# Decoder layer with causal attention, memory attention, gated spatial mixing and normalisation

A Trainium2 kernel in Tile, and a series of changes to it. Each change is traced through the code, then its result is given.

The sync queue streams weight chunks into SBUF, and `split` turns the operands of the projection, stream, branch and output products into a rounded F32R part (scalar engine) and a remainder (vector engine), so that the tensor engine sums three partial products in two or three matmuls. Two generators share the tensor engine: `classic` walks 160 half-chunk steps of projections, attention, gating and branch products, and `s_stream` walks 112 steps of a seven-product block multiplication for eight weight units. `plan` fixes how many stream steps follow each classic step, while `late` and `pending` delay evacuations, stores and the stages of attention heads. Results pass between the two through DRAM tiles such as `gl_d` and `va_d`, and PSUM is shared out as three `acc`, three `sps` and two `aux` banks. Tile accesses and slot releases give all the ordering between engines; the tail multiplies the merged activations by `w_o`, adds the residual and normalises each token tile.

## The inputs

The reference program's inputs, by name, type and shape:

~~~text
x: float32 [1, 256, 2048]
mem: float32 [1, 256, 2048]
w_in: float32 [2048, 15360]
w_mem_k: float32 [2048, 1024]
w_mem_v: float32 [2048, 1024]
w_s: float32 [8, 128, 128]
b_s: float32 [8, 128]
ln_v_g: float32 [1024]
ln_v_b: float32 [1024]
w_branch_attn: float32 [1024, 2048]
w_branch_sgu: float32 [1024, 2048]
w_branch_mem: float32 [1024, 2048]
w_out: float32 [2048, 2048]
ln_g: float32 [2048]
ln_b: float32 [2048]
~~~

## The kernel

This version passes the check below.

~~~python
from contextlib import ExitStack
import concourse.bass as bass
import concourse.tile as tile
from concourse import mybir
from concourse.masks import make_identity
from concourse._compat import with_exitstack
F32 = mybir.dt.float32
F32R = mybir.dt.float32r
AF = mybir.ActivationFunctionType
ALU = mybir.AluOpType
AX = mybir.AxisListType
P = 128
D = 2048
S = 256
W = 1024
KT = D // P
NH = 8
MH = 4
ALPHA = 2.0 ** 0.25
EPS = 1e-5
MASKED = -3.0e38
@with_exitstack
def decoder_layer(ctx, tc, xT, memT, x_tok, w_st, w_mv, w_mk, w_zc, w_qc, w_za, w_qk, w_ug, w_zg,
                  w_br, w_o, w_sT, sgu_bc, ln_g, ln_b, out):
    nc = tc.nc
    const = ctx.enter_context(tc.tile_pool(name="const", bufs=1))
    big = ctx.enter_context(tc.tile_pool(name="big", bufs=1))
    wts = ctx.enter_context(tc.tile_pool(name="wts", bufs=1))
    work = ctx.enter_context(tc.tile_pool(name="work", bufs=2))
    dram = ctx.enter_context(tc.tile_pool(name="dram", bufs=1, space=bass.MemoryType.DRAM))
    psum = ctx.enter_context(tc.tile_pool(name="psum", bufs=1, space=bass.MemoryType.PSUM))
    def w1(name, shape=(P, S)):
        return work.tile(list(shape), F32, tag="w1", name=name, bufs=8)
    def w2(name, shape=(P, 512)):
        return work.tile(list(shape), F32, tag="w2", name=name, bufs=6)
    def snap(name, shape=(P, 512)):
        return work.tile(list(shape), F32, tag="snap", name=name, bufs=5)
    def spill(name, shape, dt=F32):
        return dram.tile(list(shape), dt, tag=name, name=name)
    def new_acc(name):
        return psum.tile([P, 512], F32, tag="acc", name=name, bufs=3)
    def new_sps(name):
        return psum.tile([P, 512], F32, tag="sps", name=name, bufs=3)
    def new_aux(name, shape):
        return psum.tile(list(shape), F32, tag="aux", name=name, bufs=2)
    def split(hi, lo, v):
        nc.scalar.activation(hi, v, AF.Copy)
        nc.vector.tensor_tensor(lo, v, hi.bitcast(F32), op=ALU.subtract)
    late, pending = [], []
    def step(run):
        old = late[:]
        del late[:]
        run()
        for fn in old:
            fn()
    def tick():
        for item in list(pending):
            item.pop(0)()
            if not item:
                pending.remove(item)
    def flush():
        while late:
            step(lambda: None)
        while pending:
            tick()
    chunks, held_at = [], {}
    raw, ready, act_raw = {}, [], {}
    ptr = {"load": 0, "half": 0}
    hold = {}
    loaded = {}
    riders = {}
    def load_chunk(i):
        if 0 < i < 20:
            with tc.issue_after(loaded[i - 1].ins):
                load_one(i)
        else:
            load_one(i)
        for fn in riders.pop(i, ()):
            with tc.issue_after(loaded[i].ins):
                fn()
    def load_one(i):
        if i % 3 == 2 and i < 16 or i >= OUT and (i - OUT) % 3 == 2:
            t = big.tile([P, 2, 1024], F32, tag="vg", name=f"raw{i}")
        else:
            t = wts.tile([P, 2, 1024], F32, tag="raw", name=f"raw{i}", bufs=2)
        raw[i] = t
        if i < 8:
            a = w2(f"mraw{i}", (P, 2, S))
            act_raw[i] = a
            if i == 0:
                for kk in range(2):
                    nc.sync.dma_start(a[:, kk], memT[:, kk])
                    for c in (slice(0, 512), slice(512, 1024)):
                        loaded[i] = nc.sync.dma_start(t[:, kk, c], chunks[i][:, kk, c])
                return
            nc.sync.dma_start(a, memT[:, 2 * i:2 * i + 2, :])
        for h in range(2) if i < 4 else (slice(0, 2),):
            loaded[i] = nc.sync.dma_start(t[:, h], chunks[i][:, h])
    def room_after(i):
        return i - 3 if i <= 16 or i >= OUT + 2 else i - 2
    def load_after(c):
        while ptr["load"] < len(chunks) and room_after(ptr["load"]) <= c:
            ptr["load"] += 1
            load_chunk(ptr["load"] - 1)
    def prep_half():
        i, h = divmod(ptr["half"], 2)
        ptr["half"] += 1
        if i in held_at:
            hi, lo = held_at[i](h)
            split(hi, lo, raw[i][:, h].rearrange("p (k c) -> p k c", c=S))
        else:
            hi = wts.tile([P, 1024], F32R, tag="hi", name=f"hi{i}_{h}", bufs=3)
            lo = wts.tile([P, 1024], F32R, tag="lo", name=f"lo{i}_{h}", bufs=3)
            n = 512 if i == 0 else 1024
            for c in range(0, 1024, n):
                split(hi[:, c:c + n], lo[:, c:c + n], raw[i][:, h, c:c + n])
            ready.append((hi, lo))
        if h == 1:
            del raw[i]
            load_after(i)
    def c_half(ahead=2):
        while len(ready) < ahead + 1 and ptr["half"] < 2 * len(chunks):
            prep_half()
        return ready.pop(0)
    for w in (w_mv, w_mk, w_zc, w_qc):
        chunks += [w[j] for j in range(8)]
    chunks += [w_za[j] for j in range(3)]
    chunks += [w_br[2 * 8 + j] for j in range(8)]
    chunks += [w_za[j] for j in range(3, 8)]
    chunks += [w_qk[j] for j in range(16)]
    chunks += [w_ug[j] for j in range(3)]
    chunks += [w_br[j] for j in range(8)]
    chunks += [w_ug[j] for j in range(3, 8)]
    chunks += [w_zg[j] for j in range(8)]
    chunks += [w_br[8 + j] for j in range(8)]
    def held(i, kh):
        def dst(h):
            k0 = 8 * kh + 4 * h
            if not hold:
                hold[0] = big.tile([P, KT, 2 * S], F32R, tag="hl", name="hold")
                hold[1] = [wts.tile([P, 4, 2 * S], F32R, tag=("rA", "rB")[q % 2], name=f"hold{q}",
                                    bufs=(2, 4)[q % 2]) for q in range(4)]
            t = hold[0][:, k0:k0 + 4] if i == 0 else hold[1][k0 // 4]
            return t[:, :, 0:S], t[:, :, S:2 * S]
        return dst
    OUT = len(chunks)
    for j in range(16):
        chunks.append(w_o[j])
        if j in (4, 7, 10, 13):
            held_at[len(chunks) - 1] = held(*divmod((4, 7, 10, 13).index(j), 2))
    chunks = [c.rearrange("p (h f) -> p h f", h=2) for c in chunks]
    def channels_mm(ps, x, hi, lo, first, last):
        nc.tensor.matmul(ps, hi, x, start=first, stop=False)
        return nc.tensor.matmul(ps[:, S:2 * S], lo, x[:, 0:S], start=False, stop=last)
    def channel_tile(xs, name, fin):
        ps = new_acc(name)
        for h in range(2):
            hi, lo = c_half()
            for k in range(8):
                c = slice(k * P, (k + 1) * P)
                channels_mm(ps, xs(8 * h + k), hi[:, c], lo[:, c], h == 0 and k == 0, h == 1 and k == 7)
            if h == 1:
                def done():
                    fin(ps)
                    tick()
                late.append(done)
            yield
    def joined(out_ap, ps, name):
        lo = w1(f"{name}l")
        nc.scalar.activation(lo, ps[:, S:2 * S], AF.Copy)
        nc.vector.tensor_tensor(out_ap, ps[:, 0:S], lo, op=ALU.add)
    def rstd_of(mv, n, name):
        v = work.tile([P, n], F32, tag="rs_v", name=f"{name}v")
        r = work.tile([P, n], F32, tag="rs_r", name=f"{name}r")
        t = work.tile([P, n], F32, tag="rs_t", name=f"{name}t")
        nc.vector.tensor_scalar(v, mv[:, :, 1], EPS, None, op0=ALU.add)
        nc.scalar.activation(r, v, AF.Sqrt)
        nc.vector.reciprocal(r, r)
        nc.vector.tensor_tensor(t, r, r, op=ALU.mult)
        nc.vector.tensor_tensor(t, t, v, op=ALU.mult)
        nc.vector.tensor_scalar(t, t, -0.5, 1.5, op0=ALU.mult, op1=ALU.add)
        nc.vector.tensor_tensor(r, r, t, op=ALU.mult)
        return r
    zero = const.tile([P, P], F32, name="zero")
    nc.vector.memset(zero, 0.0)
    warm = new_aux("warm", (P, P))
    for i in range(8):
        nc.tensor.matmul(warm, zero, zero, start=True, stop=True)
    ident = const.tile([P, P], F32, name="ident")
    make_identity(nc, ident)
    mask = const.tile([P, 384], F32, name="mask")
    nc.gpsimd.memset(mask, 0.0)
    for c0 in (0, 256):
        nc.gpsimd.affine_select(out=mask[:, c0:c0 + P], in_=mask[:, c0:c0 + P], compare_op=ALU.is_ge,
                                fill=MASKED, base=0, pattern=[[-1, P]], channel_multiplier=1)
    xhl = big.tile([P, KT, 2 * S], F32R, tag="hl", name="xhl")
    xT_v = xT.rearrange("p (f g k) s -> g p f k s", f=2, g=2)
    xhl_v = xhl.rearrange("p (f g k) s -> g p f k s", f=2, g=2)
    xf_d = {(f, g): spill(f"xf{f}_{g}", (P, 4, 2 * P)) for f in (1, 2, 3, 4) for g in range(2)}
    def x_stages():
        X, F = {}, {}
        def load(g):
            def go():
                X[g] = wts.tile([P, 2, 4, S], F32, tag="rB", name=f"X{g}", bufs=4)
                nc.sync.dma_start(X[g], xT_v[g])
            return go
        def parts(g, f):
            return lambda: split(xhl_v[g][:, f, :, 0:S], xhl_v[g][:, f, :, S:2 * S], X[g][:, f])
        def sums(g):
            def go():
                F[g] = [snap(f"F{g}{i}", (P, 4, P)) for i in range(4)]
                a11, a12 = (X[g][:, f, :, 0:P] for f in range(2))
                a21, a22 = (X[g][:, f, :, P:S] for f in range(2))
                s1, s2, s3, s4 = F[g]
                nc.vector.tensor_tensor(s1, a21, a22, op=ALU.add)
                nc.vector.tensor_tensor(s2, s1, a11, op=ALU.subtract)
                nc.vector.tensor_tensor(s3, a11, a21, op=ALU.subtract)
                nc.vector.tensor_tensor(s4, a12, s2, op=ALU.subtract)
            return go
        def sum_parts(g, i):
            def go():
                t = wts.tile([P, 4, 2 * P], F32R, tag="xsf", name=f"xw{g}{i}", bufs=3)
                split(t[:, :, 0:P], t[:, :, P:2 * P], F[g][i])
                late.append(lambda: nc.sync.dma_start(xf_d[i + 1, g], t.bitcast(F32)))
            return go
        return ([load(0), load(1)], [fn for g in range(2) for fn in
                                     [parts(g, 0), parts(g, 1), sums(g)] + [sum_parts(g, i) for i in range(4)]])
    x_loads, x_work = x_stages()
    UNITS = 8
    PRODUCTS = ("M1", "M5", "M6", "M3", "M7", "M4", "M2")
    FORM = {"M5": 1, "M6": 2, "M3": 4, "M7": 3}
    rt, shl, xsf, sp = {}, {}, {}, {}
    def s_load(u, blk, h):
        if u >= UNITS:
            return
        tag, bufs = ("rA", 2) if blk == 0 else ("rB", 4)
        t = wts.tile([P, 2048], F32, tag=tag, name=f"b{blk}_{u}_{h}", bufs=bufs)
        nc.sync.dma_start(t, w_st[u, blk, h])
        rt[u, blk, h] = t
    B11, B12, B22, B21 = range(4)
    def s_sum(s):
        u, r = divmod(s, 14)
        if u >= UNITS:
            return
        p, h = divmod(r, 2)
        other = {"M5": B12, "M6": B22, "M4": B21}.get(PRODUCTS[p])
        if other is not None:
            o = rt[u, B11, h]
            nc.vector.tensor_tensor(o, rt[u, other, h], o, op=ALU.subtract)
    def s_prep(s):
        u, r = divmod(s, 14)
        if u >= UNITS:
            return
        p, h = divmod(r, 2)
        p = PRODUCTS[p]
        if p in FORM:
            t = wts.tile([P, 4, 2 * P], F32R, tag="xsf", name=f"xf{s}", bufs=3)
            nc.sync.dma_start(t.bitcast(F32), xf_d[FORM[p], h])
            xsf[s] = t
        b = lambda blk: rt[u, blk, h]
        sub = lambda o, x, y: nc.vector.tensor_tensor(o, x, y, op=ALU.subtract)
        src = {"M1": B11, "M5": B11, "M6": B11, "M4": B11, "M3": B22, "M7": B12, "M2": B21}[p]
        hi = wts.tile([P, 2048], F32R, tag="shl", name=f"sh{s}", bufs=4)
        lo = wts.tile([P, 2048], F32R, tag="shl", name=f"sl{s}", bufs=4)
        split(hi, lo, b(src))
        shl[s] = (hi, lo)
        if p == "M3":
            sub(b(B12), b(B22), b(B12))
            s_load(u, B21, h)
        elif p == "M7":
            s_load(u + 1, B12, h)
        elif p == "M4":
            s_load(u + 1, B11, h)
        elif p == "M2":
            s_load(u + 1, B22, h)
    def s_stream(finish):
        bank, kept = {}, {}
        def keep(name, ps):
            kept[name] = snap(name)
            nc.scalar.activation(kept[name], ps, AF.Copy)
        def result(u, t, n, ps, name):
            r = kept[name]
            nc.vector.tensor_tensor(r, ps, r, op=ALU.add)
            finish(u, t, n, r)
        def evacuate(u, p):
            if p == "M1":
                keep(f"k1_{u}", bank["b"])
            elif p == "M5":
                keep(f"k5_{u}", bank["d"])
            elif p == "M6":
                keep(f"k6_{u}", bank["b"])
            elif p == "M3":
                result(u, 0, 1, bank["d"], f"k6_{u}")
            elif p == "M7":
                keep(f"k7_{u}", bank["b"])
                result(u, 1, 1, bank["b"], f"k5_{u}")
            elif p == "M4":
                result(u, 1, 0, bank["c"], f"k7_{u}")
            else:
                result(u, 0, 0, bank["a"], f"k1_{u}")
        BANK = {"M1": "b", "M6": "b", "M7": "b", "M5": "d", "M3": "d", "M4": "c", "M2": "a"}
        for s in range(14 * UNITS):
            u, r = divmod(s, 14)
            p, h = divmod(r, 2)
            p = PRODUCTS[p]
            if h == 0 and p in ("M1", "M5", "M4", "M2"):
                bank[BANK[p]] = new_sps(f"s{p}_{u}")
            ps = bank[BANK[p]]
            hi, lo = shl.pop(s)
            for kk in range(4):
                k = 4 * h + kk
                if p in FORM:
                    ah, al = xsf[s][:, kk, 0:P], xsf[s][:, kk, P:2 * P]
                else:
                    k += 0 if p == "M1" else 8
                    t = P if p == "M4" else 0
                    ah, al = xhl[:, k, t:t + P], xhl[:, k, S + t:S + t + P]
                c = slice(kk * 512, (kk + 1) * 512)
                first = h == 0 and kk == 0 and p in ("M1", "M5", "M4", "M2")
                last = h == 1 and kk == 3
                nc.tensor.matmul(ps, ah, hi[:, c], start=first, stop=False, skip_group_check=True)
                nc.tensor.matmul(ps, ah, lo[:, c], start=False, stop=False, skip_group_check=True)
                nc.tensor.matmul(ps, al, hi[:, c], start=False, stop=last, skip_group_check=True)
            xsf.pop(s, None)
            s_sum(s + 3)
            s_prep(s + 2)
            if h == 1:
                late.append(lambda u=u, p=p: evacuate(u, p))
            yield
    memhl = [wts.tile([P, 4, 2 * S], F32R, tag="shl", name=f"memhl{q}", bufs=4) for q in range(4)]
    mem_k = lambda k: memhl[k // 4][:, k % 4, :]
    x_k = lambda k: xhl[:, k, :]
    mv_d = {(t, n): spill(f"mv{t}{n}", (P, 512)) for t in range(2) for n in range(2)}
    mk_d = [spill(f"mk{j}", (P, S)) for j in range(8)]
    def store(dst, src):
        late.append(lambda: nc.sync.dma_start(dst, src))
    def mem_values():
        ps = [[new_acc(f"mv{t}{n}") if t + n < 2 else new_sps(f"mv{t}{n}") for n in range(2)] for t in range(2)]
        for kp in range(8):
            if kp == 0:
                load_after(-1)
            a = act_raw.pop(kp)
            n = 1 if kp == 0 else 2
            for c in range(0, 2, n):
                k = 2 * kp + c
                d = memhl[k // 4][:, k % 4:k % 4 + n]
                split(d[:, :, 0:S], d[:, :, S:2 * S], a[:, c:c + n])
            for kk in range(2):
                k = 2 * kp + kk
                hi, lo = c_half(1 if k == 0 else 2)
                xh, xl = ([mem_k(k)[:, o + t * P:o + (t + 1) * P] for t in range(2)] for o in (0, S))
                for t in range(2):
                    for lhs, rhs in ((xh[t], hi), (xh[t], lo), (xl[t], hi)):
                        for n in range(2):
                            nc.tensor.matmul(ps[t][n], lhs, rhs[:, n * 512:(n + 1) * 512],
                                             start=(k == 0 and rhs is hi and lhs is xh[t]),
                                             stop=(k == KT - 1 and lhs is xl[t]))
                yield
        def evacuate():
            for t in range(2):
                for n in range(2):
                    v = w2(f"mvs{t}{n}")
                    if n:
                        nc.scalar.activation(v, ps[t][n], AF.Copy)
                    else:
                        nc.vector.tensor_copy(v, ps[t][n])
                    store(mv_d[t, n], v)
        late.append(evacuate)
    def mem_keys():
        for j in range(8):
            def fin(ps, j=j):
                v = w1(f"mk{j}")
                joined(v, ps, f"mk{j}")
                store(mk_d[j], v)
            yield from channel_tile(mem_k, f"mk{j}", fin)
    def run(gen):
        left = [True]
        def go():
            left[0] = next(gen, "end") != "end"
        while left[0]:
            step(go)
            yield
    first = lambda blk, h: lambda: s_load(0, blk, h)
    riders.update({4: [x_loads[0]], 5: [first(B12, 0)], 6: [x_loads[1]], 7: [first(B12, 1)],
                   10: [first(B11, 0)], 12: [first(B11, 1)]})
    for _ in run(mem_values()):
        pass
    for i, _ in enumerate(run(mem_keys())):
        if x_work:
            x_work.pop(0)()
        if i in (12, 14):
            riders[ptr["load"]] = [first(B22, i // 2 - 6)]
    while x_work:
        x_work.pop(0)()
        step(lambda: None)
    s_prep(0)
    s_prep(1)
    s_sum(2)
    yhl = {}
    def new_y(b):
        yhl[b] = big.tile([P, NH, 2 * S], F32R, tag="y", name=f"yhl{b}")
    def put_y(b, j, y):
        split(yhl[b][:, j, 0:S], yhl[b][:, j, S:2 * S], y)
    def gate_tiles(w, func, d, tiles=range(8)):
        for j in tiles:
            def fin(ps, j=j):
                v = w1(f"{w}{j}")
                joined(v, ps, f"{w}{j}")
                nc.scalar.activation(v, v, func)
                store(d[j], v)
            yield from channel_tile(x_k, f"{w}{j}", fin)
    szc_d, sza_d, gu_d = ([spill(f"{n}{j}", (P, S)) for j in range(8)] for n in ("szc", "sza", "gu"))
    MSC = float(2 * P) ** -0.5
    def mem_head(h, q):
        st = {}
        def fetch():
            st["k"] = w2(f"mkh{h}", (P, 2, S))
            st["v"] = w2(f"mvh{h}", (P, 2, S))
            for kk in range(2):
                nc.sync.dma_start(st["k"][:, kk], mk_d[2 * h + kk])
            for t in range(2):
                nc.sync.dma_start(st["v"][:, t], mv_d[t, h // 2][:, (h % 2) * S:(h % 2 + 1) * S])
        def scores():
            ps = new_aux(f"ms{h}", (P, 2, S))
            for t in range(2):
                for kk in range(2):
                    nc.tensor.matmul(ps[:, t], q[kk][:, t * P:(t + 1) * P], st["k"][:, kk],
                                     start=(t == 0 and kk == 0), stop=(t == 1 and kk == 1), skip_group_check=True)
            mx = work.tile([P, 2], F32, tag="mx", name=f"mmx{h}")
            sm = work.tile([P, 2], F32, tag="sm", name=f"msm{h}")
            nc.vector.tensor_reduce(mx, ps, axis=AX.X, op=ALU.max)
            nc.vector.tensor_scalar(mx, mx, -MSC, None, op0=ALU.mult)
            p = w2(f"mp{h}", (P, 2, S))
            for t in range(2):
                nc.scalar.activation(p[:, t], ps[:, t], AF.Exp, bias=mx[:, t:t + 1], scale=MSC,
                                     accum_out=sm[:, t:t + 1])
            nc.vector.reciprocal(sm, sm)
            for t in range(2):
                nc.scalar.activation(p[:, t], p[:, t], AF.Copy, scale=sm[:, t:t + 1])
            st["p"] = p
        def transposes():
            ps = new_aux(f"mpt{h}", (P, 2, S))
            for mi in range(2):
                for t in range(2):
                    nc.tensor.transpose(ps[:, mi, t * P:(t + 1) * P], st["p"][:, t, mi * P:(mi + 1) * P], ident)
            st["pt"] = w2(f"mptT{h}", (P, 2, S))
            nc.scalar.activation(st["pt"], ps, AF.Copy)
            st["z"] = [w1(f"szc{h}{dt}") for dt in range(2)]
            for dt in range(2):
                nc.sync.dma_start(st["z"][dt], szc_d[2 * h + dt])
        def values():
            ps = new_aux(f"mo{h}", (P, 2, S))
            for dt in range(2):
                for mi in range(2):
                    nc.tensor.matmul(ps[:, dt], st["v"][:, mi, dt * P:(dt + 1) * P], st["pt"][:, mi],
                                     start=(dt == 0 and mi == 0), stop=(dt == 1 and mi == 1), skip_group_check=True)
            for dt in range(2):
                y = st["z"][dt]
                nc.vector.tensor_tensor(y, ps[:, dt], y, op=ALU.mult)
                put_y(2, 2 * h + dt, y)
        return fetch, [scores, transposes, values]
    def mem_attention():
        for h in range(MH):
            q = [w1(f"qc{h}{kk}") for kk in range(2)]
            fetch, stages = mem_head(h, q)
            fetch()
            for kk in range(2):
                def fin(ps, kk=kk, q=q):
                    joined(q[kk], ps, f"qc{h}{kk}")
                yield from channel_tile(x_k, f"qc{h}_{kk}", fin)
            late.append(lambda stages=stages: pending.append(stages))
    SC = float(P) ** -0.5
    va_d = {(t, n): spill(f"va{t}{n}", (P, 512)) for t in range(2) for n in range(2)}
    def moba_head(h, q, k):
        st = {}
        def scores():
            ps = new_aux(f"s{h}", (P, 384))
            nc.tensor.matmul(ps[:, 0:P], q[:, 0:P], k[:, 0:P], start=True, stop=False, skip_group_check=True)
            nc.tensor.matmul(ps[:, P:384], q[:, P:S], k, start=False, stop=True, skip_group_check=True)
            p = w2(f"p{h}", (P, 384))
            nc.vector.scalar_tensor_tensor(p, ps, SC, mask, op0=ALU.mult, op1=ALU.add)
            mx = work.tile([P, 2], F32, tag="mx", name=f"mx{h}")
            sm = work.tile([P, 2], F32, tag="sm", name=f"sm{h}")
            for i, sl in enumerate((slice(0, P), slice(P, 384))):
                nc.vector.tensor_reduce(mx[:, i:i + 1], p[:, sl], axis=AX.X, op=ALU.max, negate=True)
            for i, sl in enumerate((slice(0, P), slice(P, 384))):
                nc.scalar.activation(p[:, sl], p[:, sl], AF.Exp, bias=mx[:, i:i + 1], scale=1.0,
                                     accum_out=sm[:, i:i + 1])
            nc.vector.reciprocal(sm, sm)
            for i, sl in enumerate((slice(0, P), slice(P, 384))):
                nc.scalar.activation(p[:, sl], p[:, sl], AF.Copy, scale=sm[:, i:i + 1])
            st["p"] = p
            st["v"], st["z"] = w1(f"vah{h}", (P, 2, P)), w1(f"sza{h}")
            for t in range(2):
                nc.sync.dma_start(st["v"][:, t], va_d[t, h // 4][:, (h % 4) * P:(h % 4 + 1) * P])
            nc.sync.dma_start(st["z"], sza_d[h])
        def transposes():
            ps = new_aux(f"pt{h}", (P, 384))
            for i in range(3):
                nc.tensor.transpose(ps[:, i * P:(i + 1) * P], st["p"][:, i * P:(i + 1) * P], ident)
            st["pt"] = w2(f"ptT{h}", (P, 384))
            nc.scalar.activation(st["pt"], ps, AF.Copy)
        def values():
            ps = new_aux(f"o{h}", (P, S))
            nc.tensor.matmul(ps, st["v"][:, 0], st["pt"][:, 0:S], start=True, stop=False, skip_group_check=True)
            nc.tensor.matmul(ps[:, P:S], st["v"][:, 1], st["pt"][:, S:384], start=False, stop=True,
                             skip_group_check=True)
            y = st["z"]
            nc.vector.tensor_tensor(y, ps, y, op=ALU.mult)
            put_y(0, h, y)
        return [scores, transposes, values]
    def block_attention():
        for h in range(NH):
            q, k = w1(f"qT{h}"), w1(f"kT{h}")
            for t, n in ((q, "q"), (k, "k")):
                def fin(ps, t=t, n=n):
                    joined(t, ps, f"{n}{h}")
                yield from channel_tile(x_k, f"{n}{h}", fin)
            late.append(lambda h=h, q=q, k=k: pending.append(moba_head(h, q, k)))
    vg = [None]
    vstat = {}
    def sgu_norm():
        v = vg[0]
        vst = work.tile([P, 2, 2, 6], F32, tag="vst", name="vst")
        vmv = work.tile([P, 2, 2], F32, tag="vmv", name="vmv")
        def first():
            for t in range(2):
                for n in range(2):
                    c = slice(n * 512, (n + 1) * 512)
                    nc.scalar.activation(v[:, t, c], v[:, t, c], AF.Gelu_apprx_tanh)
                    nc.vector.bn_stats(vst[:, t, n], v[:, t, c])
        def second():
            for t in range(2):
                nc.vector.bn_aggr(vmv[:, t], vst[:, t].rearrange("p a b -> p (a b)"))
            vr = rstd_of(vmv, 2, "vg")
            for t in range(2):
                nc.vector.tensor_scalar(v[:, t], v[:, t], vmv[:, t, 0:1], vr[:, t:t + 1], op0=ALU.subtract,
                                        op1=ALU.mult)
        return [first, second]
    def sgu_gate(j):
        st = {}
        def fetch():
            st["c"] = w2(f"sc{j}", (P, 3, P))
            st["w"] = w1(f"ws{j}", (P, P))
            st["u"] = w1(f"gu{j}")
            nc.sync.dma_start(st["c"], sgu_bc[j].partition_broadcast(P))
            nc.sync.dma_start(st["w"], w_sT[:, j * P:(j + 1) * P])
            nc.sync.dma_start(st["u"], gu_d[j])
            nc.gpsimd.affine_select(out=st["w"], in_=st["w"], compare_op=ALU.is_ge,
                                    fill=0.0, base=0, pattern=[[1, P]], channel_multiplier=-1)
        def scale():
            v = vg[0][:, :, j * P:(j + 1) * P]
            for i, op in ((0, ALU.mult), (1, ALU.add)):
                nc.vector.tensor_tensor(v, v, st["c"][:, i][:, None, :].to_broadcast([P, 2, P]), op=op)
        def mix(z):
            ps = new_aux(f"mix{j}", (P, 2, P))
            for c in range(2):
                nc.tensor.matmul(ps[:, c], vg[0][:, c, j * P:(j + 1) * P], st["w"], start=(c == 0), stop=(c == 1),
                                 skip_group_check=True)
            m = w1(f"m{j}", (P, 2, P))
            nc.vector.tensor_tensor(m, ps, st["c"][:, 2][:, None, :].to_broadcast([P, 2, P]), op=ALU.add)
            m2 = m.rearrange("p c t -> p (c t)")
            nc.vector.tensor_tensor(m2, m2, st["u"], op=ALU.mult)
            nc.vector.tensor_tensor(m2, m2, z, op=ALU.mult)
            put_y(1, j, m2)
        return fetch, scale, mix
    def gating():
        for j in range(8):
            fetch, scale, mix = sgu_gate(j)
            fetch()
            def fin(ps, j=j, scale=scale, mix=mix):
                scale()
                z = w1(f"zg{j}")
                joined(z, ps, f"zg{j}")
                nc.scalar.activation(z, z, AF.Silu)
                pending.append([lambda: None, lambda: mix(z)])
            yield from channel_tile(x_k, f"zg{j}", fin)
    gl_d = {(b, t, n): spill(f"gl{b}{t}{n}", (P, 512)) for b in range(3) for t in range(2) for n in range(4)}
    mc_d = {(i, t, n): spill(f"mc{i}{t}{n}", (P, 512)) for i in range(2) for t in range(2) for n in range(4)}
    mhl = []
    def gated_branch(b, order):
        for n in range(4):
            ps = [new_acc(f"b{b}_{n}{t}") for t in range(2)]
            g, prev = {}, {}
            for t in range(2):
                g[t] = w2(f"sg{b}{t}{n}")
                nc.sync.dma_start(g[t], gl_d[b, t, n])
                nc.scalar.activation(g[t], g[t], AF.Sigmoid)
            for half in range(4):
                hi, lo = c_half()
                for kk in range(2):
                    k = 2 * half + kk
                    c = slice(kk * 512, (kk + 1) * 512)
                    for t in range(2):
                        yh, yl = (yhl[b][:, k, o + t * P:o + (t + 1) * P] for o in (0, S))
                        nc.tensor.matmul(ps[t], yh, hi[:, c], start=(k == 0), stop=False)
                        nc.tensor.matmul(ps[t], yh, lo[:, c], start=False, stop=False)
                        nc.tensor.matmul(ps[t], yl, hi[:, c], start=False, stop=(k == 7))
                if half == 3:
                    late.append(lambda n=n, ps=ps, g=g: gated(b, order, n, ps, g))
                elif n == 0:
                    late.append(tick)
                yield
    def gated(b, order, n, ps, g):
        for t in range(2):
            if order:
                prev = w2(f"mp{b}{t}{n}")
                nc.sync.dma_start(prev, mc_d[order - 1, t, n])
            nc.vector.tensor_tensor(g[t], ps[t], g[t], op=ALU.mult)
            if order:
                nc.vector.tensor_tensor(g[t], g[t], prev, op=ALU.add)
            if order < 2:
                store(mc_d[order, t, n], g[t])
            else:
                pending.append([lambda t=t: merged(n, t, g[t])])
        tick()
    def merged(n, t, m):
        if t == 0:
            mhl.append(wts.tile([P, 4, 2 * S], F32R, tag="shl", name=f"mhl{n}", bufs=4))
        ps = new_aux(f"mT{n}{t}", (P, 4, P))
        for i in range(4):
            nc.tensor.transpose(ps[:, i], m[:, i * P:(i + 1) * P], ident)
        split(mhl[n][:, :, t * P:(t + 1) * P], mhl[n][:, :, S + t * P:S + (t + 1) * P], ps)
    def s_finish(u, t, n, r):
        if u in GATES:
            b, half = GATES[u]
            store(gl_d[b, t, 2 * half + n], r)
        elif u == 2:
            store(va_d[t, n], r)
        else:
            if vg[0] is None:
                vg[0] = big.tile([P, 2, W], F32, tag="vg", name="vg")
            nc.scalar.activation(vg[0][:, t, n * 512:(n + 1) * 512], r, AF.Copy)
            if (t, n) == (0, 0):
                pending.append(sgu_norm())
    GATES = {0: (2, 0), 1: (2, 1), 3: (0, 0), 4: (0, 1), 6: (1, 0), 7: (1, 1)}
    def classic():
        yield from gate_tiles("zc", AF.Silu, szc_d)
        new_y(2)
        yield from mem_attention()
        yield from gate_tiles("za", AF.Silu, sza_d, range(3))
        yield from gated_branch(2, 0)
        yield from gate_tiles("za", AF.Silu, sza_d, range(3, 8))
        new_y(0)
        yield from block_attention()
        yield from gate_tiles("ug", AF.Gelu_apprx_tanh, gu_d, range(3))
        yield from gated_branch(0, 1)
        yield from gate_tiles("ug", AF.Gelu_apprx_tanh, gu_d, range(3, 8))
        new_y(1)
        yield from gating()
        yield from gated_branch(1, 2)
    S_STEPS = 14 * UNITS
    KINDS = ([(16, 1.2), (16, 1.75), (6, 1.2), (16, 1.3), (10, 1.2), (32, 1.65), (6, 1.2), (16, 1.6), (10, 1.2),
              (16, 2.2), (16, 1.9)])
    C_COST = [cost for n, cost in KINDS for _ in range(n)]
    DUE = {38: 14, 46: 28, 64: 42, 102: 56, 110: 70, 126: 84, 144: 98, 152: 112}
    S_COST = 3.2
    def pace(share):
        plan, busy, time, s = [], 0.0, 0.0, 0
        for i, cost in enumerate(C_COST):
            busy, time, n = busy + cost, time + 2.35, 0
            lag = max(busy - share * time, -2.0)
            busy = share * time + lag
            while i >= 4 and s < S_STEPS and n < 2 and (busy + S_COST <= share * (time + 2.25) or
                                                        any(i + 3 >= at and s < due for at, due in DUE.items())):
                busy, time, s, n = busy + S_COST, time + 2.25, s + 1, n + 1
            plan.append(n)
        return plan, s
    share = 0.80
    while pace(share)[1] < S_STEPS or sum(pace(share)[0][:148]) < S_STEPS:
        share += 0.005
    plan = pace(share)[0]
    cs, ss = classic(), s_stream(s_finish)
    for i, _ in enumerate(run(cs)):
        for _ in range(plan[i] if i < len(plan) else 0):
            step(lambda: next(ss))
    flush()
    xres = big.tile([P, 2, D], F32, tag="y", name="xres")
    nc.sync.dma_start(xres, x_tok.rearrange("t p d -> p t d"))
    g_bc = wts.tile([P, D], F32, tag="rB", name="g_bc", bufs=4)
    nc.sync.dma_start(g_bc, ln_g.partition_broadcast(P))
    b_bc = wts.tile([P, D], F32, tag="rB", name="b_bc", bufs=4)
    nc.sync.dma_start(b_bc, ln_b.partition_broadcast(P))
    fst = work.tile([P, 2, 8, 6], F32, tag="fst", name="fst", bufs=1)
    def out_mm(ps, t, k, hi, lo, n, first, last):
        m = mhl[k // 4][:, k % 4]
        mh, ml = m[:, t * P:(t + 1) * P], m[:, S + t * P:S + (t + 1) * P]
        nc.tensor.matmul(ps[:, 0:n], mh, hi, start=first, stop=False)
        nc.tensor.matmul(ps[:, 0:n], mh, lo, start=False, stop=False)
        nc.tensor.matmul(ps[:, 0:n], ml, hi, start=False, stop=last)
    def residual(ps, t, c0, n):
        r = xres[:, t, c0:c0 + n]
        nc.vector.scalar_tensor_tensor(r, r, ALPHA, ps[:, 0:n], op0=ALU.mult, op1=ALU.add)
        for c in range(c0, c0 + n, 256):
            nc.vector.bn_stats(fst[:, t, c // 256], xres[:, t, c:c + 256])
    def normalise(t):
        mv2 = work.tile([P, 1, 2], F32, tag="fmv", name=f"fmv{t}")
        nc.vector.bn_aggr(mv2[:, 0], fst[:, t].rearrange("p a b -> p (a b)"))
        rs = rstd_of(mv2, 1, f"f{t}")
        for c0, n in ((0, 512), (512, 512), (1024, 512), (1536, 256), (1792, 256)):
            c = slice(c0, c0 + n)
            r = xres[:, t, c]
            nc.vector.scalar_tensor_tensor(r, r, mv2[:, 0, 0:1], g_bc[:, c], op0=ALU.subtract, op1=ALU.mult)
            nc.vector.scalar_tensor_tensor(r, r, rs[:, 0:1], b_bc[:, c], op0=ALU.mult, op1=ALU.add)
            nc.sync.dma_start(out[t, :, c], r)
    for n in range(3):
        ps = [new_acc(f"o{n}_{t}") for t in range(2)]
        for kq in range(8):
            hi, lo = c_half()
            for kk in range(2):
                k = 2 * kq + kk
                c = slice(kk * 512, (kk + 1) * 512)
                for t in range(2):
                    out_mm(ps[t], t, k, hi[:, c], lo[:, c], 512, k == 0, k == KT - 1)
        for t in range(2):
            residual(ps[t], t, n * 512, 512)
    for t in range(2):
        for i, c0 in enumerate((1536, 1792)):
            ps = new_sps(f"o{3 + i}_{t}")
            for k in range(KT):
                v = hold[0][:, k] if i == 0 else hold[1][k // 4][:, k % 4]
                out_mm(ps, t, k, v[:, 0:S], v[:, S:2 * S], S, k == 0, k == KT - 1)
            residual(ps, t, c0, S)
        normalise(t)
_ARGS = ['xT', 'memT', 'x_tok', 'w_st', 'w_mv', 'w_mk', 'w_zc', 'w_qc', 'w_za', 'w_qk', 'w_ug', 'w_zg',
         'w_br', 'w_o', 'w_sT', 'sgu_bc', 'ln_g', 'ln_b']
def _layout(inputs):
    import numpy as np
    a = {n: np.asarray(v) for n, v in inputs.items()}
    def act_t(v):
        return v[0].T.reshape(KT, P, S).transpose(1, 0, 2)
    def stat(w):
        k, n = w.shape
        return w.reshape(k // P, P, n // P, P).transpose(2, 1, 0, 3).reshape(n // P, P, k)
    def mov(w):
        return w.reshape(8, 2, P, W).transpose(0, 2, 1, 3).reshape(8, P, 2 * W)
    def blocks(w):
        b = w.reshape(2, 2, 4, P, 2, 512).transpose(0, 4, 1, 3, 2, 5).reshape(2, 2, 2, P, D)
        return np.stack([b[0, 0], b[0, 1], b[1, 1], b[1, 0]])
    w_in = a["w_in"]
    col = lambda i, n=W: w_in[:, i * W:i * W + n]
    q, k = stat(col(0)), stat(col(1))
    br = [a[n].reshape(2, 4, P, 4, 512).transpose(3, 0, 2, 1, 4).reshape(8, P, D)
          for n in ("w_branch_attn", "w_branch_sgu", "w_branch_mem")]
    wide = a["w_out"][:, :1536].reshape(4, 4, P, 3, 512).transpose(3, 0, 2, 1, 4).reshape(12, P, D)
    narrow = a["w_out"][:, 1536:].reshape(2, 8, P, 2, S).transpose(3, 0, 2, 1, 4).reshape(4, P, D)
    w_o = [wide[:4], narrow[:1], wide[4:6], narrow[1:2], wide[6:8], narrow[2:3], wide[8:10], narrow[3:], wide[10:]]
    gate = lambda b, half: col(9 + 2 * b + half)
    return {
        "xT": act_t(a["x"]),
        "memT": act_t(a["mem"]),
        "x_tok": a["x"].reshape(2, P, D),
        "w_st": np.stack([blocks(w) for w in (gate(2, 0), gate(2, 1), col(2), gate(0, 0), gate(0, 1), col(5),
                                              gate(1, 0), gate(1, 1))]),
        "w_mv": mov(a["w_mem_v"]),
        "w_mk": stat(a["w_mem_k"]),
        "w_zc": stat(col(8)),
        "w_qc": stat(col(7)),
        "w_za": stat(col(3)),
        "w_qk": np.stack([q, k], 1).reshape(16, P, D),
        "w_ug": stat(col(4)),
        "w_zg": stat(col(6)),
        "w_br": np.concatenate(br, 0),
        "w_o": np.concatenate(w_o, 0),
        "w_sT": a["w_s"].transpose(2, 0, 1).reshape(P, W),
        "sgu_bc": np.stack([v.reshape(8, P) for v in (a["ln_v_g"], a["ln_v_b"], a["b_s"])], 1),
        "ln_g": a["ln_g"],
        "ln_b": a["ln_b"],
    }
def kernel(**inputs):
    import numpy as _np
    import concourse.bacc as _bacc
    import concourse.tile as _tile
    from concourse import mybir as _mybir
    from concourse.bass_utils import run_bass_kernel_spmd as _run
    nc = _bacc.Bacc("TRN2", target_bir_lowering=False, num_devices=1, dynamic_dma_scratch_size=1024)
    laid = _layout(inputs)
    arrays, args = {}, []
    for name in _ARGS:
        v = _np.ascontiguousarray(laid[name])
        arrays[f"in_{name}_dram"] = v
        args.append(nc.dram_tensor(f"in_{name}_dram", v.shape, _mybir.dt.from_np(v.dtype), kind="ExternalInput").ap())
    args.append(nc.dram_tensor("out_0_dram", (2, P, D), F32, kind="ExternalOutput").ap())
    with _tile.TileContext(nc, schedule_with_timeline_sim=True) as tc:
        decoder_layer(tc, *args)
    r = _run(nc, [arrays], core_ids=[0])
    return _np.asarray(r.results[0]["out_0_dram"]).reshape(1, S, D)
~~~

## The check

Each version is built for the chip and then run in the instruction-level simulator with its race detector on. The run must end, and the outputs must be finite and agree with the reference within bounds. A version can fail by a data race (a PSUM bank conflict among them), a semaphore race, a deadlock, NaN or inf, wrong values, a read of memory that it has not written, or a refusal by the build. The simulator fills memory that was never written with NaN and refuses most reads of bytes that still belong to an earlier tile. Tile gives a tile its slot at its first write; tiles of one tag take their slots in the order in which the code first writes them, while other ready work may be reordered; a deadlock over slots is found when the kernel is built.

## Change 1, to the kernel above

This one passes the check and is taken as given; a later change starts from it.

~~~diff
--- before.py
+++ after.py
@@ -687,7 +687,7 @@
         mh, ml = m[:, t * P:(t + 1) * P], m[:, S + t * P:S + (t + 1) * P]
         nc.tensor.matmul(ps[:, 0:n], mh, hi, start=first, stop=False)
         nc.tensor.matmul(ps[:, 0:n], mh, lo, start=False, stop=False)
-        nc.tensor.matmul(ps[:, 0:n], ml, hi, start=False, stop=last)
+        return nc.tensor.matmul(ps[:, 0:n], ml, hi, start=False, stop=last)
     def residual(ps, t, c0, n):
         r = xres[:, t, c0:c0 + n]
         nc.vector.scalar_tensor_tensor(r, r, ALPHA, ps[:, 0:n], op0=ALU.mult, op1=ALU.add)
@@ -714,13 +714,24 @@
                     out_mm(ps[t], t, k, hi[:, c], lo[:, c], 512, k == 0, k == KT - 1)
         for t in range(2):
             residual(ps[t], t, n * 512, 512)
+    rest = []
+    for i in range(2):
+        c = slice(i * 512, (i + 1) * 512)
+        rest.append((new_aux(f"rest{i}", (P, 512)), w2(f"rg{i}")))
+        nc.tensor.matmul(rest[i][0], ident, b_bc[:, c], start=True, stop=False, skip_group_check=True)
+        nc.vector.tensor_tensor(rest[i][1], xres[:, 1, c], g_bc[:, c], op=ALU.mult)
     for t in range(2):
         for i, c0 in enumerate((1536, 1792)):
             ps = new_sps(f"o{3 + i}_{t}")
             for k in range(KT):
                 v = hold[0][:, k] if i == 0 else hold[1][k // 4][:, k % 4]
-                out_mm(ps, t, k, v[:, 0:S], v[:, S:2 * S], S, k == 0, k == KT - 1)
+                mm = out_mm(ps, t, k, v[:, 0:S], v[:, S:2 * S], S, k == 0, k == KT - 1)
             residual(ps, t, c0, S)
+        if t == 1:
+            idle = new_sps("idle")
+            with tc.issue_after(mm.ins):
+                for _ in range(9):
+                    nc.tensor.matmul(idle[:, 0:P], zero, zero, start=True, stop=True)
         normalise(t)
 _ARGS = ['xT', 'memT', 'x_tok', 'w_st', 'w_mv', 'w_mk', 'w_zc', 'w_qc', 'w_za', 'w_qk', 'w_ug', 'w_zg',
          'w_br', 'w_o', 'w_sT', 'sgu_bc', 'ln_g', 'ln_b']
~~~

## Change 2, to the kernel above

~~~diff
--- before.py
+++ after.py
@@ -322,7 +322,6 @@
                 nc.tensor.matmul(ps, ah, lo[:, c], start=False, stop=False, skip_group_check=True)
                 nc.tensor.matmul(ps, al, hi[:, c], start=False, stop=last, skip_group_check=True)
             xsf.pop(s, None)
-            s_sum(s + 3)
             s_prep(s + 2)
             if h == 1:
                 late.append(lambda u=u, p=p: evacuate(u, p))
@@ -338,7 +337,8 @@
         ps = [[new_acc(f"mv{t}{n}") if t + n < 2 else new_sps(f"mv{t}{n}") for n in range(2)] for t in range(2)]
         for kp in range(8):
             if kp == 0:
-                load_after(-1)
+                load_chunk(0)
+                ptr["load"] = 1
             a = act_raw.pop(kp)
             n = 1 if kp == 0 else 2
             for c in range(0, 2, n):
@@ -355,6 +355,8 @@
                             nc.tensor.matmul(ps[t][n], lhs, rhs[:, n * 512:(n + 1) * 512],
                                              start=(k == 0 and rhs is hi and lhs is xh[t]),
                                              stop=(k == KT - 1 and lhs is xl[t]))
+                if kp in (5, 6) and kk == 0:
+                    x_loads[kp - 5]()
                 yield
         def evacuate():
             for t in range(2):
~~~

The change drops the call `s_sum(s + 3)` from `s_stream`, has `mem_values` load only chunk 0 at its start, and calls `x_loads` from `mem_values` too. Two things are to be checked: whether every `B11` tile holds the difference its product needs when `s_prep` splits it, and whether the four `rB` slots suffice for the `X` and `B12` tiles in the order of their first writes.

`s_sum` alone forms the differences for `M5`, `M6` and `M4`, in place in `rt[u, B11, h]`. It acts on steps 2, 3, 4, 5, 10 and 11 of each unit's 14, which makes 48 updates over eight units. After the diff its one call is `s_sum(2)`: unit 0, `M5`, half 0. `s_prep` still takes `B11` as `src` for all three products. Step 3 splits raw `B11`; step 4 splits B12 - B11 where `M6` needs B22 - B12 + B11; from unit 1 on, all three products multiply raw `B11`.

The `riders` first write `rB` as `X0`, a `B12` half, `X1`, a `B12` half. The new calls load a second `X0` and `X1`. The first pair then has no reader, so each is released after its own load and its slot is reused. `sums(0)` and `sums(1)` free the second pair before the `B22` loads. Four slots suffice.

The run ends with finite data, but quadrants (0, 1), (1, 0) and (1, 1) of the units are wrong in `gl_d`, `va_d` and `vg`, and so is the output.

Verdict: it gives wrong values.

Result: the version gave wrong values.

~~~text
output 0 (1, 256, 2048): relative error 1.192e+00 (under 2e-2 is asked for); farthest at (0, 227, 1596): 64.88892364501953 for -78.16485595703125
~~~

## Change 3, to the kernel above

~~~diff
--- before.py
+++ after.py
@@ -208,10 +208,10 @@
             return lambda: split(xhl_v[g][:, f, :, 0:S], xhl_v[g][:, f, :, S:2 * S], X[g][:, f])
         def sums(g):
             def go():
-                F[g] = [snap(f"F{g}{i}", (P, 4, P)) for i in range(4)]
+                F[g] = wts.tile([P, 4, 4, P], F32, tag="rA", name=f"F{g}", bufs=2)
                 a11, a12 = (X[g][:, f, :, 0:P] for f in range(2))
                 a21, a22 = (X[g][:, f, :, P:S] for f in range(2))
-                s1, s2, s3, s4 = F[g]
+                s1, s2, s3, s4 = (F[g][:, i] for i in range(4))
                 nc.vector.tensor_tensor(s1, a21, a22, op=ALU.add)
                 nc.vector.tensor_tensor(s2, s1, a11, op=ALU.subtract)
                 nc.vector.tensor_tensor(s3, a11, a21, op=ALU.subtract)
@@ -220,7 +220,7 @@
         def sum_parts(g, i):
             def go():
                 t = wts.tile([P, 4, 2 * P], F32R, tag="xsf", name=f"xw{g}{i}", bufs=3)
-                split(t[:, :, 0:P], t[:, :, P:2 * P], F[g][i])
+                split(t[:, :, 0:P], t[:, :, P:2 * P], F[g][:, i])
                 late.append(lambda: nc.sync.dma_start(xf_d[i + 1, g], t.bitcast(F32)))
             return go
         return ([load(0), load(1)], [fn for g in range(2) for fn in
~~~

The change keeps the four activation sums of each group `g` in one `rA` tile `F[g]` instead of four `snap` tiles, and `sum_parts` reads slices of it. Two things are to be checked: whether each slice `F[g][:, i]` carries the sum that belongs in `xf_d[i + 1, g]`, and whether an `rA` slot comes free for each `F[g]` given when the `B11` tiles are loaded and last read.

`s1` to `s4` are the slices `F[g][:, 0]` to `F[g][:, 3]`, and `sum_parts(g, i)` splits `F[g][:, i]` and stores it in `xf_d[i + 1, g]`. `FORM` reads these numbers back for `M5`, `M6`, `M7` and `M3`. The tile has 2048 elements per partition, the size of every `rA` tile, so the contents are right.

`rA` has two slots. The riders on chunks 10 and 12 load the two `B11` halves by the second step of `mem_keys`; `sums(0)` is the third item of `x_work`, so `F[0]` comes third. A `B11` half is last read by `s_prep` for `M4`, after `s_sum(4)` or `s_sum(5)` has read the matching `B22` half. Both `B22` loads need an `rB` slot, and the four are held by `X[0]`, `X[1]` and two `B12` halves. The `B12` halves wait for `M3`, which reads `B22`. `X[1]` waits for `sums(1)`, whose `F[1]` queues behind `F[0]`. `X[0]` waits for `sums(0)`, whose first instruction writes `F[0]`. The circle `F[0]`, `B11`, `B22`, `X[0]`, `F[0]` is closed, and the build cannot place the tiles.

Verdict: it deadlocks.

Result: the version deadlocked.

~~~text
DeadlockException: Deadlock detected!
Tile F0_554 (needed by I-555, InstTensorTensor from kernel.py::215) is waiting for a slot of tag 'rA' of pool 'wts' (bufs=2); all of that tag's slots are held by b0_0_0_418, b0_0_1_505.
Tile b2_0_0_839 (needed by I-840, InstDMACopy from kernel.py::238) is waiting for a slot of tag 'rB' of pool 'wts' (bufs=4); all of that tag's slots are held by X0_188, X1_268, b1_0_0_228, b1_0_1_308.
Tile raw40_2904 (needed by I-2905, InstDMACopy from kernel.py::98) is waiting for a slot of tag 'raw' of pool 'wts' (bufs=2); all of that tag's slots are held by raw38_2740, raw39_2815.
Tile b2_11_2853 (needed by I-2867, InstMatmult from kernel.py::596) is waiting for a slot of tag 'acc' of pool 'psum' (bufs=3); all of that tag's slots are held by b2_00_2689, b2_01_2690, b2_10_2852.
[cut]
~~~

## Change 4, to the kernel above

~~~diff
--- before.py
+++ after.py
@@ -381,15 +381,13 @@
             step(go)
             yield
     first = lambda blk, h: lambda: s_load(0, blk, h)
-    riders.update({4: [x_loads[0]], 5: [first(B12, 0)], 6: [x_loads[1]], 7: [first(B12, 1)],
-                   10: [first(B11, 0)], 12: [first(B11, 1)]})
+    riders.update({4: [x_loads[0]], 6: [x_loads[1]], 9: [first(B12, 0)], 11: [first(B12, 1)],
+                   13: [first(B11, 0)], 14: [first(B11, 1)], 16: [first(B22, 0)], 17: [first(B22, 1)]})
     for _ in run(mem_values()):
         pass
     for i, _ in enumerate(run(mem_keys())):
         if x_work:
             x_work.pop(0)()
-        if i in (12, 14):
-            riders[ptr["load"]] = [first(B22, i // 2 - 6)]
     while x_work:
         x_work.pop(0)()
         step(lambda: None)
@@ -650,8 +648,8 @@
         yield from gating()
         yield from gated_branch(1, 2)
     S_STEPS = 14 * UNITS
-    KINDS = ([(16, 1.2), (16, 1.75), (6, 1.2), (16, 1.3), (10, 1.2), (32, 1.65), (6, 1.2), (16, 1.6), (10, 1.2),
-              (16, 2.2), (16, 1.9)])
+    KINDS = ([(16, 1.2), (16, 1.75), (6, 1.2), (16, 1.3), (10, 1.2), (32, 1.65), (6, 1.9), (16, 1.8), (10, 1.4),
+              (16, 1.9), (16, 1.9)])
     C_COST = [cost for n, cost in KINDS for _ in range(n)]
     DUE = {38: 14, 46: 28, 64: 42, 102: 56, 110: 70, 126: 84, 144: 98, 152: 112}
     S_COST = 3.2
~~~

The change attaches the first `B12` and `B11` loads to later chunks in `riders` and the first `B22` loads to the fixed chunks 16 and 17, and alters four step costs in `KINDS`. Two things are to be checked: whether the `rB` slots of `X0` and `X1` can be released before the `B22` loads need them, and whether the new `plan` still has `s_stream` write `va_d`, `gl_d` and `vg` before `classic` reads them.

`load_after` admits chunk 16 once chunk 13 is split and chunk 17 once chunk 15 is. `rB` is therefore first written as `X0`, `X1`, two `B12` halves and two `B22` halves, and the `B22` loads ride at steps 9 and 13 of `mem_keys`, counted from 0. `x_work` gives up one item per step: `sums(0)`, the last reader of `X0`, at step 2, and `sums(1)`, the last reader of `X1`, at step 9. Both write only `snap` tiles, freed by splits into `xsf`, and neither needs `B22`. Two of the four slots come free.

`pace` raises `share` until all 112 stream steps fall within the first 148 classic steps; with the new costs it stops at 0.995. Before classic steps 38, 46, 64, 102, 110, 126 and 144 the plan has run 31, 40, 61, 86, 91, 103 and 112 stream steps, where `DUE` asks for 14, 28, 42, 56, 70, 84 and 98. The smallest lead is 12, more than the two `late` rounds between a product and its store. Every read of `gl_d`, `va_d` and `vg` follows its write.

Verdict: it passes the check.

Result: the version passed the check.

## Change 5, on top of change 1

~~~diff
--- before.py
+++ after.py
@@ -697,7 +697,19 @@
         mv2 = work.tile([P, 1, 2], F32, tag="fmv", name=f"fmv{t}")
         nc.vector.bn_aggr(mv2[:, 0], fst[:, t].rearrange("p a b -> p (a b)"))
         rs = rstd_of(mv2, 1, f"f{t}")
-        for c0, n in ((0, 512), (512, 512), (1024, 512), (1536, 256), (1792, 256)):
+        if t == 1:
+            nm = work.tile([P, 1], F32, tag="nm", name="nm")
+            nc.vector.scalar_tensor_tensor(nm, mv2[:, 0, 0:1], -1.0, rs, op0=ALU.mult, op1=ALU.mult)
+            dr, dm = w1("diag_r", (P, P)), w1("diag_m", (P, P))
+            nc.vector.tensor_scalar(dr, ident, rs[:, 0:1], None, op0=ALU.mult)
+            nc.vector.tensor_scalar(dm, ident, nm[:, 0:1], None, op0=ALU.mult)
+            for i in range(2):
+                c = slice(i * 512, (i + 1) * 512)
+                nc.tensor.matmul(rest[i][0], dr, rest[i][1], start=False, stop=False, skip_group_check=True)
+                nc.tensor.matmul(rest[i][0], dm, g_bc[:, c], start=False, stop=True, skip_group_check=True)
+                nc.scalar.activation(xres[:, t, c], rest[i][0], AF.Copy)
+                nc.sync.dma_start(out[t, :, c], xres[:, t, c])
+        for c0, n in ((0, 512), (512, 512), (1024, 512), (1536, 256), (1792, 256))[2 * t:]:
             c = slice(c0, c0 + n)
             r = xres[:, t, c]
             nc.vector.scalar_tensor_tensor(r, r, mv2[:, 0, 0:1], g_bc[:, c], op0=ALU.subtract, op1=ALU.mult)
~~~

The change computes the first 1024 output columns of token tile 1 by adding two diagonal matmuls to each `rest` tile, copying the result into `xres` and storing it. Two things are to be checked: whether each `rest` bank still holds `b_bc` with its written-bits set when the `start=False` matmuls arrive, and whether `rest[i][1]`, `dr` and `dm` together give the same normalised value as the replaced loop.

Each `rest` tile fills one 2 KiB bank, 512 F32 columns on 128 partitions, and its first matmul, `ident` by `b_bc`, has `start=True` and covers all of it. The PSUM page of the Trainium skill states that such a matmul leaves the written-bits of its columns set, that only TensorE changes these bits, and that a matmul without the flag adds where they are set. The two tiles keep both `aux` slots, no later `new_aux` call exists, and `idle` lies in an `sps` bank. The `start=False` matmuls write the same tile, so they are ordered behind the first and add to `b_bc`.

A diagonal matrix is its own transpose: `dr` scales row p of `rest[i][1]` by `rs`, and `dm` scales row p of `g_bc` by `nm`, which is -mean·rs. `rest[i][1]` is x·g, read before `xres` is overwritten. The sum b + rs·x·g - mean·rs·g equals (x - mean)·g·rs + b, the loop's expression. `[2 * t:]` leaves columns 1024 to 2047 of tile 1 to the loop, so all 2048 are stored.

Verdict: it passes the check.

Result: the version passed the check.
